# A change to a kernel

A Trainium2 kernel in Tile. Each change is traced through the code before it is run; then its result is given, and at the end why.

## The inputs

From the reference program:

~~~python
D_MODEL = 1024
BATCH = 1
SEQ = 2048
DEPTH = 1
D_MIX = 2 * D_MODEL
D_POOL = D_MIX // 2
D_MLSTM = D_MIX - D_POOL
POOL_WINDOWS = (2, 4, 8, 16)
N_POOL_GROUPS = len(POOL_WINDOWS)
POOL_GROUP_DIM = D_POOL // N_POOL_GROUPS
N_HEADS = 4
HEAD_DIM = D_MLSTM // N_HEADS
QKV_BLOCK = 4
N_QKV_BLOCKS = D_MLSTM // QKV_BLOCK
CONV_WIDTH = 5
CHUNK = 128
N_DIRS = 2
EPS = 1e-6
NEG_INF = -1e30
kernel_name = "hymba_pool_mlstm_bidir_block"
_drawn_inputs = setup_inputs
def setup_inputs(seed: int = 0) -> dict:
    key = jax.random.key(seed)
    ks = jax.random.split(key, 20)
    nrm = jax.random.normal
    f32 = jnp.float32
    x = nrm(ks[0], (BATCH, SEQ, D_MODEL), f32)
    norm_in_g = 1.0 + 0.1 * nrm(ks[1], (DEPTH, D_MODEL), f32)
    w_in = nrm(ks[2], (DEPTH, D_MODEL, 2 * D_MIX), f32) * D_MODEL ** -0.5
    pool_w = nrm(ks[3], (DEPTH, N_POOL_GROUPS, POOL_GROUP_DIM, POOL_GROUP_DIM), f32) * POOL_GROUP_DIM ** -0.5
    pool_scale = 1.0 + 0.1 * nrm(ks[4], (DEPTH, D_POOL), f32)
    conv_w = nrm(ks[5], (DEPTH, CONV_WIDTH, D_MLSTM), f32) * CONV_WIDTH ** -0.5
    conv_b = 0.01 * nrm(ks[6], (DEPTH, D_MLSTM), f32)
    w_q = nrm(ks[7], (DEPTH, N_QKV_BLOCKS, QKV_BLOCK, QKV_BLOCK), f32) * QKV_BLOCK ** -0.5
    w_k = nrm(ks[8], (DEPTH, N_QKV_BLOCKS, QKV_BLOCK, QKV_BLOCK), f32) * QKV_BLOCK ** -0.5
    w_v = nrm(ks[9], (DEPTH, N_QKV_BLOCKS, QKV_BLOCK, QKV_BLOCK), f32) * QKV_BLOCK ** -0.5
    w_gates = nrm(ks[10], (DEPTH, N_DIRS, 3 * D_MLSTM, 2 * N_HEADS), f32) * (3 * D_MLSTM) ** -0.5
    b_i = 0.1 * nrm(ks[11], (DEPTH, N_DIRS, N_HEADS), f32)
    b_f = jnp.linspace(3.0, 6.0, N_HEADS, dtype=f32) + 0.1 * nrm(ks[12], (DEPTH, N_DIRS, N_HEADS), f32)
    b_gates = jnp.concatenate([b_i, b_f], axis=-1)
    mh_norm_w = 1.0 + 0.1 * nrm(ks[13], (DEPTH, D_MLSTM), f32)
    skip_w = 1.0 + 0.1 * nrm(ks[14], (DEPTH, D_MLSTM), f32)
    w_out = nrm(ks[15], (DEPTH, D_MIX, D_MODEL), f32) * D_MIX ** -0.5
    norm_out_g = 1.0 + 0.1 * nrm(ks[16], (D_MODEL,), f32)
    return {"x": x, "norm_in_g": norm_in_g, "w_in": w_in, "pool_w": pool_w, "pool_scale": pool_scale,
            "conv_w": conv_w, "conv_b": conv_b, "w_q": w_q, "w_k": w_k, "w_v": w_v,
            "w_gates": w_gates, "b_gates": b_gates, "mh_norm_w": mh_norm_w, "skip_w": skip_w,
            "w_out": w_out, "norm_out_g": norm_out_g}
def setup_inputs(seed=0):
    import zlib
    import numpy as np
    out = dict(_drawn_inputs(seed))
    spreads = {}
    factors = {'conv_b': 4.176}
    for name, (base, spread) in spreads.items():
        noise = np.random.default_rng([zlib.crc32(name.encode()), seed]).standard_normal(out[name].shape)
        drawn = base * np.exp(spread * noise) if base else spread * noise
        out[name] = __import__('jax').numpy.asarray(drawn.astype(out[name].dtype))
    for name, factor in factors.items():
        out[name] = (out[name] * factor).astype(out[name].dtype)
    return out
~~~

## The kernel

This version passes the check below. Parts that the changes do not touch are left out, as marked.

~~~python
from contextlib import ExitStack
import numpy as np
import concourse.bass as bass
import concourse.tile as tile
from concourse import mybir
from concourse.masks import make_identity
from concourse._compat import with_exitstack
F32 = mybir.dt.float32
F32R = mybir.dt.float32r
AF = mybir.ActivationFunctionType
ALU = mybir.AluOpType
PSUM = bass.MemoryType.PSUM
DRAM = bass.MemoryType.DRAM
P = 128
S = 2048
D = 1024
KT = D // P
NB = 4
BT = S // NB
NH = 4
HD = 256
NC = S // P
E = HD + 2
# ... lines 24 to 27 left out
FIRST = 7 * P
HALO = S // 2 - FIRST + 2
def edge_factors():
    cols = []
    spans = []
    for w in WINDOWS:
        left = (w - 1) // 2
        right = w - 1 - left
# ... lines 36 to 42 left out
def hymba_block(ctx, tc, xT, x, w_in, wpxT, pool_w, bqT, bkT, bvT, bv, w_g, b_g, par, edge, w_out, g_out, out):
    nc = tc.nc
    def open_pool(stack, name, bufs=1, side="left", **kw):
        return stack.enter_context(tc.tile_pool(name=name, bufs=bufs, side=side, reuse_waits="tile", **kw))
    cpool = open_pool(ctx, "cpool")
    dram = ctx.enter_context(tc.tile_pool(name="dram", bufs=1, space=DRAM))
# ... lines 49 to 53 left out
    sz_s = dram.tile([8, P, S], F32, name="sz_s")
# ... lines 55 to 66 left out
    par_sb = cpool.tile([P, 8, 10], F32, name="par_sb")
# ... lines 68 to 72 left out
    ob = open_pool(ctx, "ob", bufs=4)
    pga = ExitStack()
    gap = open_pool(pga, "gap")
    gacc = gap.tile([P, NC, 16], F32, name="gacc")
    bg = gap.tile([P, 16], F32, name="bg")
    def split(src, hi, lo, lo_eng, hi_eng=None):
        if hi_eng is None:
            nc.scalar.copy(hi, src)
        else:
            hi_eng.tensor_copy(hi, src)
        lo_eng.tensor_tensor(lo, src, hi.bitcast(F32), op=ALU.subtract)
    PRODUCTS = ("P1", "P5", "P6", "P2", "P7", "P3", "P4")
    keep = ExitStack()
    kp = open_pool(keep, "kp")
# ... lines 87 to 91 left out
    ap = open_pool(ph1, "ap", side="right")
    psp = open_pool(ph1, "psp", side="right", space=PSUM)
    bstack = {k: ExitStack() for k in reversed(PRODUCTS)}
    bpool = {k: open_pool(stack, f"b{k}", side="right") for k, stack in bstack.items()}
    B, A, raw, sums = {}, {}, {}, {}
    ordered = []
    def pe(ins):
        return tc.keep_in_program_order(ins) if ordered else ins
    def load_raw(u):
# ... lines 101 to 107 stand in the diff
        a11, a12, a21, a22 = w1[:, :4], w1[:, 4:], w2[:, :4], w2[:, 4:]
        x, y, op_ = {"P5": lambda: (a21, a22, ALU.add), "P6": lambda: (sums["P5"], a11, ALU.subtract),
# ... lines 110 to 136 stand in the diff
        if k in ("P1", "P5", "P6"):
            pending.append(lambda: snap(k, ps))
        elif k == "P4":
            pending.append(lambda: put(1, 0, ps, None))
        else:
# ... lines 142 to 149 stand in the diff
            xs[t, kt] = pool.tile([P, BT], F32, name=f"x{t}{kt}")
            nc.sync.dma_start(out=xs[t, kt], in_=xT[2 * p + t][:, kt, :])
    def squares(t, kt):
        sq = ob.tile([P, BT], F32, name="op")
        nc.scalar.activation(sq, xs[t, kt], AF.Square)
        if kt == 0:
            rn[t] = xq[t].tile([P, BT], F32, name=f"rn{t}")
# ... lines 157 to 159 left out
    def norm_sums(pool, t):
        ss = psg.tile([P, 512], F32, name="pg")
        for i in range(4):
            nc.tensor.matmul(ss[:, i:i + 1], lhsT=rn[t][:, i * P:(i + 1) * P], rhs=ones[:, 0:1], start=True, stop=True)
        rs[t] = pool.tile([P, 4], F32, name=f"rs{t}")
        nc.vector.tensor_scalar(rs[t], ss[:, 0:4], 1.0 / D, EPS, op0=ALU.mult, op1=ALU.add)
        nc.gpsimd.tensor_tensor(rs[t], rs[t], mhalf, op=ALU.pow)
    def norm_spread(t):
        rb = psg.tile([P, BT], F32, name="pg")
        for i in range(4):
            nc.tensor.matmul(rb[:, i * P:(i + 1) * P], lhsT=rs[t][:, i:i + 1].to_broadcast([P, P]), rhs=ident,
                             start=True, stop=True)
        nc.scalar.copy(rn[t], rb)
# ... lines 173 to 227 stand in the diff
    def load_maps(p, i):
        mv = mvs[i] = hwp.tile([P, 2, 16 + P], F32, name="mv", bufs=4)
        if p:
# ... lines 231 to 233 left out
        for name, src in (("k", bkT), ("v", bvT)):
            t[name] = hwp.tile([P, P], F32, name=f"bl{name}")
            nc.sync.dma_start(out=t[name], in_=src[i])
        wq = t["q"] = hwp.tile([P, P + 48], F32, name="blq")
# ... lines 238 to 240 left out
    def make_maps(i):
        mv, t = mvs[i], small.pop(i)
# ... lines 243 to 246 left out
        nc.tensor.matmul(pg[:, P + 16:P + 32], lhsT=t["v"], rhs=wq[:, P + 32:], start=True, stop=True)
        nc.scalar.copy(mv[:, 0, :16], pg[:, P:P + 16])
        nc.scalar.mul(mv[:, 0, 16:], pg[:, :P], HD ** -0.5)
# ... lines 250 to 256 stand in the diff
        else:
# ... lines 258 to 268 stand in the diff
    def conv_silu(p, i, a, n):
        c, m = cs[i, a], n * P
        nc.scalar.activation(c[:, :m], c[:, :m], AF.Silu, bias=par_sb[:, i, 5:6])
        nc.sync.dma_start(out=cT_s[i][:, a:a + m], in_=c[:, :m])
    def headwise(p, i, a, n, v):
        h, half, j = i // 2, i % 2, a // P
        src, off, dst = (mxs[i], at(p, a), v_s) if v else (cs.pop((i, a)), 0, kk_s)
        w = P + 2 if v and half else P
        st = sp.tile([P, 4, 16 + P + 2], F32, name="tokst", bufs=3)
        if w > P:
            nc.gpsimd.memset(st[:, :, 16 + P:17 + P], 1.0)
            nc.gpsimd.memset(st[:, :, 17 + P:], 0.0)
        for e2 in range(0, n, 2):
            m = min(2, n - e2)
            ps = psk.tile([P, 2, 16 + P], F32, name="hw")
            for e in range(m):
                o = off + (e2 + e) * P
                nc.tensor.matmul(ps[:, e, :], lhsT=src[:, o:o + P], rhs=mvs[i][:, v], start=True, stop=True)
            nc.scalar.copy(st[:, e2:e2 + m, :16 + P], ps[:, :m])
        gb = gacc[:, j:j + n, :]
        nc.gpsimd.tensor_tensor(gb, gb, st[:, :n, :16], op=ALU.add)
        nc.sync.dma_start(out=dst[h][:, j:j + n, half * P:half * P + w], in_=st[:, :n, 16:16 + w])
        if not v:
            toks[i, a] = st
    def keys_across(p, i, a, n):
        kk = toks.pop((i, a))
        ps = psk.tile([P, BT], F32, name="hw")
        for e in range(n):
            nc.tensor.transpose(ps[:, e * P:(e + 1) * P], kk[:, e, 16:16 + P], ident)
        kkT = sp.tile([P, BT], F32, name="kkTb", bufs=2)
        nc.scalar.copy(kkT[:, :n * P], ps[:, :n * P])
        nc.sync.dma_start(out=kkT_s[i][:, a:a + n * P], in_=kkT[:, :n * P])
    CHUNKS = (((0, 4), (4 * P, 3)), tuple((FIRST + 3 * n * P, 3) for n in range(3)))
    def put_mx(p, u):
        def put(e, t, ps, other):
            i = 2 * u[1] + e
# ... lines 305 to 307 left out
            a = at(p, p * S // 2 + t * BT)
            dst = mxs[i][:, a:a + BT]
            if other is None:
                nc.scalar.copy(dst, ps)
            else:
                nc.vector.tensor_tensor(dst, ps, other, op=ALU.add)
            if p == 0 and t == 1:
                nc.sync.dma_start(out=mt_s[i], in_=mxs[i][:, FIRST:])
        made = set()
        return put
    def put_z(p, u):
        def put(e, t, ps, other):
# ... lines 320 to 336 stand in the diff
                nc.gpsimd.memset(ux[:, W16 + S // 2:], 0.0)
                nc.gpsimd.tensor_copy(sz[:, :W8], szt[:, i])
            else:
                nc.gpsimd.memset(ux[:, W8:W16], 0.0)
        def put(e, t, ps, other):
            if not got:
                begin()
            ux, sz = got
            if e == 0:
# ... lines 346 to 354 stand in the diff
        i = u[1]
        g = i // 2
        win = WINDOWS[g]
        left = (win - 1) // 2
        if p == 0:
            nc.gpsimd.tensor_copy(uxt[:, i], ux[:, S // 2:S // 2 + W16])
            nc.gpsimd.tensor_copy(szt[:, i], sz[:, S // 2:S // 2 + W8])
        n_out = S // 2 + (W8 if p else -W8)
        xv = ux[:, :n_out + 2 * W8] if p else ux[:, W8:W8 + n_out + 2 * W8]
        sv = sz[:, :n_out] if p else sz[:, W8:W8 + n_out]
        tot, span, n = xv, n_out + 2 * W8, 1
# ... lines 366 to 372 stand in the diff
        o = W8 - left
        e0, nl, e1, nr = SPANS[g]
        if p:
            nc.vector.tensor_tensor(tot[:, o + n_out - nr:o + n_out], tot[:, o + n_out - nr:o + n_out],
                                    ed[:, e1:e1 + nr], op=ALU.mult)
        elif nl:
            nc.vector.tensor_tensor(tot[:, o:o + nl], tot[:, o:o + nl], ed[:, e0:e0 + nl], op=ALU.mult)
        nc.vector.scalar_tensor_tensor(xv[:, W8:W8 + n_out], in0=tot[:, o:o + n_out], scalar=1.0 / win,
                                       in1=xv[:, W8:W8 + n_out], op0=ALU.mult, op1=ALU.subtract)
        yield
        nc.vector.scalar_tensor_tensor(sv, in0=xv[:, W8:W8 + n_out], scalar=par_sb[:, i, 6:7], in1=sv,
                                       op0=ALU.mult, op1=ALU.mult)
        a = S // 2 - W8 if p else 0
        nc.sync.dma_start(out=yp_s[i][:, a:a + n_out], in_=sv)
    def gate_rows(gp):
# ... lines 388 to 397 left out
        nc.vector.scalar_tensor_tensor(e, in0=fx2, scalar=-1.0, in1=fx2, op0=ALU.mult, op1=ALU.max)
        nc.scalar.activation(e, e, AF.Exp, scale=-1.0)
# ... lines 400 to 402 left out
        nc.vector.tensor_tensor(z, z, e, op=ALU.mult)
        z2 = gp.tile([P, P], F32, name="z2")
        nc.vector.tensor_tensor(z2, z, z, op=ALU.mult)
        yield
        acc = gp.tile([P, P], F32, name="acc")
        nc.vector.tensor_scalar(acc, z2, 1.0 / 17, 1.0 / 15, op0=ALU.mult, op1=ALU.add)
# ... lines 409 to 414 stand in the diff
        lf = gp.tile([P, NC, 8], F32, name="lf")
        nc.vector.scalar_tensor_tensor(lf.rearrange("p a b -> p (a b)"), in0=acc, scalar=-2.0, in1=fx2,
                                       op0=ALU.mult, op1=ALU.add)
        yield
        lfr = gp.tile([P, 2, NC, 4], F32, name="lfr")
        lir = gp.tile([P, 2, NC, 4], F32, name="lir")
        nc.vector.tensor_copy(lfr[:, 0], lf[:, :, 0:4])
        nc.vector.tensor_copy(lir[:, 0], gacc[:, :, 0:4])
# ... lines 423 to 429 stand in the diff
        pb = psg.tile([P, 512], F32, name="pg")
        nc.tensor.matmul(pb[:, :64], lhsT=le, rhs=lfr2[:, :64], start=True, stop=True)
        nc.tensor.matmul(pb[:, 64:P], lhsT=ge, rhs=lfr2[:, 64:], start=True, stop=True)
        b_tok = gp.tile([P, P], F32, name="b_tok")
        nc.vector.tensor_copy(b_tok, pb[:, :P])
        nc.vector.tensor_tensor(a_tok, lir2, b_tok, op=ALU.subtract)
        yield
# ... lines 437 to 441 left out
        for n in (1, 2, 4, 8, 16, 32, 64):
            g2 = gp.tile([P, P], F32, name="g2", bufs=2)
            nc.vector.tensor_copy(g2, gT)
# ... lines 445 to 450 stand in the diff
        yield
        pr = psg.tile([P, 512], F32, name="pg")
        nc.tensor.matmul(pr[:, 0:1], lhsT=lfr2, rhs=ones[:, 0:1], start=True, stop=True)
# ... lines 454 to 456 left out
        yield
# ... lines 458 to 461 left out
        yield
        mrow = gp.tile([1, 2, NC + 1, 4], F32, name="mrow")
        nc.vector.memset(mrow, 0.0)
        la4 = rows[:, 0].rearrange("p (d s h) -> p d s h", d=2, s=NC)
        ll4 = rows[:, 1].rearrange("p (d s h) -> p d s h", d=2, s=NC)
        glr = gp.tile([1, 2, NC, 4], F32, name="glr")
# ... lines 468 to 473 stand in the diff
        decr = gp.tile([1, 2, NC, 4], F32, name="decr")
        nc.vector.tensor_tensor(decr, mpr, glr, op=ALU.subtract)
        flat = lambda t: t.rearrange("p a b c -> p (a b c)")
        nc.scalar.activation(flat(decr), flat(decr), AF.Exp)
        yield
# ... lines 479 to 485 left out
        yield
        ngl = gp.tile([P, 1], F32, name="ngl")
        nc.vector.tensor_scalar(ngl, mg[:, 1:2], -1.0, None, op0=ALU.mult)
# ... lines 489 to 492 left out
        nc.scalar.activation(wr, gm, AF.Exp, scale=-1.0, bias=mg[:, 0:1])
# ... lines 494 to 496 left out
        yield
# ... lines 498 to 501 left out
        nc.scalar.activation(em_tok, em_tok, AF.Exp, scale=-1.0)
        nc.vector.tensor_copy(ws_tok, pr[:, 2 * P:3 * P])
    events = {}
    def at_slot(g, where, what, *args):
        events.setdefault((g, where), []).append(lambda: what(*args))
    def run_events(g, where):
# ... lines 508 to 547 stand in the diff
    def fold_steps(n):
        for _ in range(n):
            next(folds, None)
    def start_gates():
        nonlocal psg
        pmp.close()
        left["g"] = ExitStack()
        gates["pool"] = open_pool(left["g"], "gp")
        psg = open_pool(left["g"], "psq", bufs=2, space=PSUM)
        gates["rows"] = gate_rows(gates["pool"])
    def gate_step():
        if "rows" in gates and next(gates["rows"], "end") == "end":
# ... lines 560 to 667 stand in the diff
    pga.close()
    cbp = open_pool(ctx, "cbp", bufs=16)
    wst = open_pool(ctx, "wst", bufs=3)
    psu = open_pool(ctx, "psu", space=PSUM)
# ... lines 672 to 681 stand in the diff
        t["kw"] = t["pool"].tile([P, HD], F32, name="kw")
        nc.scalar.activation(t["kw"], t["k"], AF.Copy, scale=ws_tok[:, t["r"]:t["r"] + 1])
    def update(t, prev, pool, name, bufs):
        ps = psu.tile([P, 2, 512], F32, name="upd")
        for m in range(2):
            ms = slice(m * P, (m + 1) * P)
            pe(nc.tensor.matmul(ps[:, m, :E], lhsT=t["kw"][:, ms], rhs=t["v"], start=True, stop=True))
        new = pool.tile([P, 2, E], F32, name=name, bufs=bufs)
        if prev is None:
            nc.vector.tensor_copy(new, ps[:, :, :E])
        else:
            r = t["r"]
            nc.vector.scalar_tensor_tensor(new, in0=prev, scalar=dec_bc[:, r:r + 1], in1=ps[:, :, :E],
                                           op0=ALU.mult, op1=ALU.add)
        return new
    cb, bkv = {}, {}
    def backward(h, j):
        cb[h, j - 1] = update(bkv.pop((h, j)), cb.get((h, j)), cbp, "cb", 16)
    op = go = None
# ... lines 701 to 712 stand in the diff
            backward(*f)
            if firsts and firsts[0] in bkv:
                weigh_keys(bkv[firsts[0]])
    weights, wo, chores = {}, {}, []
    def load_out(half, n, queue=nc.sync):
        staged = []
        def load(kt):
            k0 = half * D + kt * P
            staged.append(wst.tile([P, 512], F32, name="wost"))
            queue.dma_start(out=staged[-1], in_=w_out[k0:k0 + P, n * 512:(n + 1) * 512])
        def parts(kt):
            hi = wo[n].tile([P, 512], F32R, name=f"woh{kt}{n}")
            lo = wo[n].tile([P, 512], F32R, name=f"wol{kt}{n}")
            split(staged[kt], hi, lo, nc.vector)
            weights[half, n].append((hi, lo))
        weights[half, n] = []
        for i in range(10):
            if i < 8:
                chores.append(lambda kt=i: load(kt))
            if i > 1:
                chores.append(lambda kt=i - 2: parts(kt))
    ys = {}
    def load_y(half, j):
        js = slice(j * P, (j + 1) * P)
        y = yp.tile([P, 8, P], F32, name="y", bufs=1)
# ... lines 738 to 740 left out
        def part(k):
            ks = slice(k * 2, k * 2 + 2)
            split(y[:, ks], yh[:, ks], yl[:, ks], nc.vector)
# ... lines 744 to 748 left out
    def out_product(y, half, n, o, nxt, last):
        yh, yl = finish_y(y)
        ps = pso.tile([P, 512], F32, name="po")
        for kt in range(8):
            while len(weights[half, n]) <= kt:
                chores.pop(0)()
            hi, lo = weights[half, n][kt]
# ... lines 756 to 770 left out
    def fillers():
        first = [(0, 0), (0, 1), (1, 0), (1, 1)]
        tiles = [(n, j) for j in range(2, NC - 2) for n in range(2)]
        last = [(n, j + NC - 2) for n, j in first]
        pooled = [(0, *p) for p in first + tiles + last]
        pieces = pooled + [(1, *p) for p in first + [(n, j) for j in range(2, NC) for n in range(2)]]
# ... lines 777 to 782 left out
        for i, (half, n, j) in enumerate(pieces):
# ... lines 784 to 790 left out
            nxt = keys[i + 1:i + (3 if keys[i + 1:i + 2] == keys[i:i + 1] else 2)]
# ... lines 792 to 819 left out
        for _ in range(n):
# ... lines 821 to 823 left out
    def load_step(h, j):
# ... lines 825 to 828 left out
                held[name] = fp.tile([P, 2, 2 * P], F32, name=name, bufs=2 if name == "kkT" else 3)
                nc.sync.dma_start(out=held[name], in_=src[hs, :, ts].rearrange("a p t -> p a t"))
        tj = slice((j % 2) * P, (j % 2 + 1) * P)
        kkT, cT, sz = (held[name][:, :, tj] for name in ("kkT", "cT", "sz"))
# ... lines 833 to 856 left out
            pe(nc.tensor.matmul(sT[:, :P], lhsT=a["kkT"][:, m, :], rhs=a["cT"][:, m, :], start=(m == 0),
                                stop=(m == 1)))
# ... lines 859 to 912 left out
        a["py"] = pss.tile([P, 2, P], F32, name="py")
        for m in range(2):
            pe(nc.tensor.transpose(a["py"][:, m, :], a["hh"][:, m * P:(m + 1) * P], ident))
# ... lines 916 to 925 left out
    def store_step(a, eng):
        h, j, yt = a["h"], a["j"], a["yt"]
        eng.tensor_tensor(yt, yt, a["sz"], op=ALU.mult)
        nc.sync.dma_start(out=ym_s[2 * h:2 * h + 2, :, j * P:(j + 1) * P].rearrange("a p t -> p a t"), in_=yt)
        if h == NH - 1:
            done.append(j)
# ... lines 932 to 936 left out
    def get(s):
        return live.get(s) if 0 <= s < steps else None
    def behind(s):
        h, j = divmod(s, NC)
        return (h + 1, NC - j) if 0 <= h and h + 1 < NH and j else None
    ordered.append(True)
    yp = fp = None
    def room(k):
        nonlocal yp, fp
        if k == 1:
            wo[0] = open_pool(ctx, "wo0")
            load_out(0, 0, nc.scalar)
        elif k == 3:
            yp = open_pool(ctx, "yp", bufs=2)
            ys[0, 0] = load_y(0, 0)
        elif k == 5:
            fp = open_pool(ctx, "fp", bufs=3)
            live[0] = load_step(0, 0)
            live[1] = load_step(0, 1)
        for _ in range(6):
            if chores:
                chores.pop(0)()
# ... lines 959 to 976 stand in the diff
    ph1.close()
    tp = open_pool(ctx, "tp", bufs=2)
    wo[1] = open_pool(ctx, "wo1")
    pb = ExitStack()
    bp = open_pool(pb, "bp", bufs=2, side="right")
    psn = open_pool(ctx, "psn", space=PSUM)
    pss = open_pool(ctx, "pss", space=PSUM)
    V, G = nc.vector, nc.gpsimd
    order = (
        ("store", 3, V), ("denominators_2", 1), ("ratio_0", 1),
# ... lines 987 to 990 left out
        ("exponentials", -1), ("weigh", -2, G), ("normalise_0", 1), ("weigh_scores", -1), ("fill_rest", 0),
# ... lines 992 to 994 left out
    pieces = dict(
# ... lines 996 to 998 left out
        transposes=transpose_step, join=join, store=store_step)
    for n, piece in (("denominators", denominators), ("moments", moments), ("normalise", normalise)):
        pieces.update({f"{n}_{k}": lambda t, *e, k=k, piece=piece: piece(t, k, *e) for k in range(4)})
    backs = dict(back_keys=weigh_keys)
    def run(span):
        for s in span:
            if s == 48:
                pb.close()
# ... lines 1007 to 1068 left out
def kernel(**inputs):
# ... lines 1070 to 1072 left out
    arrays, args = {}, []
    for name, a in _layout(**{k: np.asarray(v) for k, v in inputs.items()}).items():
        a = np.ascontiguousarray(a)
        arrays[f"in_{name}"] = a
        args.append(nc.dram_tensor(f"in_{name}", a.shape, mybir.dt.from_np(a.dtype), kind="ExternalInput").ap())
# ... lines 1078 to 1082 left out
~~~

## The check

Each version is built for the chip and then run in the instruction-level simulator with its race detector on. The run must end, and the outputs must be finite and agree with the reference within bounds. A version can fail by a data race, a semaphore race, a deadlock, NaN or inf, wrong values, a read of memory that it has not written, or a refusal by the build. The simulator fills memory that was never written with NaN and refuses most reads of bytes that still belong to an earlier tile. Tile gives a tile its slot at its first write; tiles of one tag take their slots in the order in which the code first writes them, while other ready work may be reordered; a deadlock over slots is found when the kernel is built.

## Change 1, to the kernel above

~~~diff
--- before.py
+++ after.py
@@ -101,7 +101,7 @@
         kind, i = u
         n = {"m": 16, "z": 24}.get(kind)
         for e, t in enumerate((wp_s[i], w_in[8 + i]) if n is None else (w_in[n + 2 * i], w_in[n + 1 + 2 * i])):
-            raw[u, e] = ap.tile([P, KT, P], F32, name=f"w{e}")
+            raw[u, e] = ap.tile([P, KT, P], F32, name=f"w{e}", bufs=2)
             nc.sync.dma_start(out=raw[u, e], in_=t)
     def sum_a(u, k):
         w1, w2 = raw[u, 0], raw[u, 1]
@@ -110,27 +110,32 @@
                      "P7": lambda: (a11, a21, ALU.subtract), "P3": lambda: (a12, sums["P6"], ALU.subtract)}[k]()
         sums[k] = ap.tile([P, 4, P], F32, name="sum", bufs=3)
         nc.gpsimd.tensor_tensor(sums[k], x, y, op=op_)
-    def prepare_a(u, k):
+    def high_a(u, k):
         v = {"P1": raw[u, 0][:, :4], "P2": raw[u, 0][:, 4:], "P4": raw[u, 1][:, 4:]}
-        hi = ap.tile([P, 4, P], F32R, name=f"ah{k}")
-        lo = ap.tile([P, 4, P], F32R, name=f"al{k}")
-        split(v[k] if k in v else sums[k], hi, lo, nc.vector)
-        A[k] = (hi, lo)
-    banks, snaps, pending = {}, {}, []
+        v = v[k] if k in v else sums[k]
+        hi = ap.tile([P, 4, P], F32R, name="ah", bufs=4)
+        nc.scalar.copy(hi, v)
+        A[u, k] = (hi, v)
+    def low_a(u, k):
+        hi, v = A[u, k]
+        lo = ap.tile([P, 4, P], F32R, name="al", bufs=4)
+        nc.vector.tensor_tensor(lo, v, hi.bitcast(F32), op=ALU.subtract)
+        A[u, k] = (hi, lo)
+    banks, snaps, pending, late = {}, {}, [], []
     def snap(name, ps):
         snaps[name] = ap.tile([P, BT], F32, name=name)
         nc.scalar.copy(snaps[name], ps)
-    def product(k, put, middle):
+    def product(u, k, put, between):
         if k == "P1":
             banks["y"] = psp.tile([P, BT], F32, name="psy", bufs=2)
         bank = "x" if k == "P2" else "z" if k in ("P5", "P3") else "y"
         if k in ("P5", "P2"):
             banks[bank] = psp.tile([P, BT], F32, name=f"ps{bank}")
         ps, first = banks[bank], k in ("P1", "P5", "P2")
-        (ah, al), (bh, bl) = A.pop(k), B[k]
+        (ah, al), (bh, bl) = A.pop((u, k)), B[k]
         for q in range(4):
-            if q == 2:
-                middle()
+            if q:
+                between(q)
             for n, (l, r) in enumerate(((ah, bh), (ah, bl), (al, bh))):
                 pe(nc.tensor.matmul(ps, lhsT=l[:, q, :], rhs=r[:, q, :], start=(first and q == 0 and n == 0),
                                     stop=(q == 3 and n == 2), skip_group_check=not first))
@@ -142,8 +147,12 @@
             e, t, other = {"P2": (0, 0, "P1"), "P7": (1, 1, "P5"), "P3": (0, 1, "P6")}[k]
             pending.append(lambda: put(e, t, ps, snaps[other]))
     def read_banks():
+        last = late[:]
+        late.clear()
         while pending:
             pending.pop(0)()
+        for what in last:
+            what()
     xs, rn, rs, xq = {}, {}, {}, {}
     def load_x(pool, p, t):
         for kt in range(KT):
@@ -173,55 +182,68 @@
     def scale_x(t, kt):
         nc.vector.scalar_tensor_tensor(xs[t, kt], in0=xs[t, kt], scalar=par_sb[:, kt, 9:10], in1=rn[t], op0=ALU.mult,
                                        op1=ALU.mult)
-    def prepare_b(k):
+    def block(k, q):
+        return xs[{"P7": 1, "P3": 1}.get(k, 0), q + (4 if k in ("P2", "P3", "P4") else 0)]
+    def sum_b(k, eng):
+        for q in range(4):
+            x11, x12, x21, x22 = xs[0, q], xs[1, q], xs[0, 4 + q], xs[1, 4 + q]
+            x, y = {"P5": (x12, x11), "P6": (x22, x11), "P7": (x22, x12), "P4": (x21, x11)}[k]
+            eng.tensor_tensor(block(k, q), x, y, op=ALU.subtract)
+    def high_b(k):
         hi = bpool[k].tile([P, 4, BT], F32R, name=f"bh{k}")
         lo = bpool[k].tile([P, 4, BT], F32R, name=f"bl{k}")
         for q in range(4):
-            x11, x12, x21, x22 = xs[0, q], xs[1, q], xs[0, 4 + q], xs[1, 4 + q]
-            v = {"P1": x11, "P5": x11, "P6": x11, "P2": x21, "P7": x12, "P3": x22, "P4": x21}[k]
-            if k in ("P5", "P6", "P7", "P4"):
-                x, y = {"P5": (x12, x11), "P6": (x22, x11), "P7": (x22, x12), "P4": (x21, x11)}[k]
-                (nc.vector if k in ("P5", "P6") else nc.gpsimd).tensor_tensor(v, x, y, op=ALU.subtract)
-            split(v, hi[:, q], lo[:, q], nc.vector)
+            nc.scalar.copy(hi[:, q], block(k, q))
         B[k] = (hi, lo)
-    plan = [("m", i) for i in range(4)] + [("z", 0)] + [("p", i) for i in range(8)] + [("z", i) for i in range(1, 4)]
+    def low_b(k):
+        hi, lo = B[k]
+        for q in range(4):
+            nc.vector.tensor_tensor(lo[:, q], block(k, q), hi[:, q].bitcast(F32), op=ALU.subtract)
+    plan = [("m", 0), ("z", 0), ("m", 1), ("z", 1), ("m", 2), ("m", 3), *(("p", i) for i in range(8)), ("z", 2), ("z", 3)]
     pmp = ExitStack()
     psk = open_pool(pmp, "psk", bufs=3, space=PSUM)
     psg = open_pool(pmp, "psg", space=PSUM)
-    def fold(g):
-        pwh = fop.tile([P, 2, HD], F32R, name="pwh")
-        pwl = fop.tile([P, 2, HD], F32R, name="pwl")
-        for ct in range(2):
-            pw = fop.tile([P, HD], F32, name="wt", bufs=3)
-            nc.sync.dma_start(out=pw, in_=pool_w[g][:, ct, :])
-            split(pw, pwh[:, ct, :], pwl[:, ct, :], nc.gpsimd)
-        wts = {}
-        def load(kt):
-            wts[kt] = fop.tile([P, 2, P], F32, name="wt", bufs=3)
-            nc.sync.dma_start(out=wts[kt], in_=wpxT[g][:, :, kt * P:(kt + 1) * P])
-        def parts(kt):
-            wh = fop.tile([P, 2, P], F32R, name="wh", bufs=2)
+    def fold():
+        pws, wts, whs, pss_ = {}, {}, {}, {}
+        pieces = [(g, kt) for g in range(4) for kt in range(KT)]
+        def load(g, kt):
+            if kt == 0:
+                pw = fop.tile([P, 2, HD], F32, name="pw")
+                nc.sync.dma_start(out=pw, in_=pool_w[g])
+                pws[g] = pw
+            wts[g, kt] = fop.tile([P, 2, P], F32, name="wt", bufs=4)
+            nc.sync.dma_start(out=wts[g, kt], in_=wpxT[g][:, :, kt * P:(kt + 1) * P])
+        def high(g, kt):
+            wh = fop.tile([P, 2, P], F32R, name="wh", bufs=3)
             wl = fop.tile([P, 2, P], F32R, name="wlf", bufs=2)
-            split(wts.pop(kt), wh, wl, nc.gpsimd)
-            return wh, wl
-        load(0)
-        load(1)
-        nxt = parts(0)
-        yield
-        for kt in range(KT):
-            wh, wl = nxt
-            if kt + 2 < KT:
-                load(kt + 2)
-            if kt + 1 < KT:
-                nxt = parts(kt + 1)
-            ps = psk.tile([P, 2, P], F32, name="hw")
+            nc.scalar.copy(wh, wts[g, kt])
+            whs[g, kt] = wh, wl
+            if kt == 0:
+                pwh = fop.tile([P, 2, HD], F32R, name="pwh")
+                pwl = fop.tile([P, 2, HD], F32R, name="pwl")
+                pws[g] = pws[g], pwh, pwl
+        def low(g, kt):
+            wh, wl = whs[g, kt]
+            nc.gpsimd.tensor_tensor(wl, wts.pop((g, kt)), wh.bitcast(F32), op=ALU.subtract)
+            if kt == 0:
+                pw, pwh, pwl = pws[g]
+                split(pw, pwh, pwl, nc.gpsimd)
+        def multiply(g, kt):
+            wh, wl = whs.pop((g, kt))
+            _, pwh, pwl = pws[g]
+            ps = pss_[g, kt] = psk.tile([P, 2, P], F32, name="hw")
             for ct in range(2):
                 for n, (l, r) in enumerate(((wh, pwh), (wh, pwl), (wl, pwh))):
                     nc.tensor.matmul(ps, lhsT=l[:, ct, :], rhs=r[:, ct, :], start=(ct == 0 and n == 0),
                                      stop=(ct == 1 and n == 2))
+        def store(g, kt):
             st = fop.tile([P, 2, P], F32, name="st")
-            nc.scalar.copy(st, ps)
+            nc.scalar.copy(st, pss_.pop((g, kt)))
             nc.scalar.dma_start(out=wp_s[2 * g:2 * g + 2, :, kt, :].rearrange("c p n -> p c n"), in_=st)
+        for t in range(-3, len(pieces) + 1):
+            for lag, what in ((-3, load), (1, store), (0, multiply), (-1, low), (-2, high)):
+                if 0 <= t - lag < len(pieces):
+                    what(*pieces[t - lag])
             yield
     mvs, mxs, cs, small, toks = {}, {}, {}, {}, {}
     mxp = sp = hwp = zp = None
@@ -250,7 +272,7 @@
         nc.scalar.copy(mv[:, 1, :16], pg[:, P + 16:P + 32])
         nc.sync.dma_start(out=mv_s[i], in_=mv)
     def new_mx(p, i):
-        mx = mxs[i] = mxp.tile([P, (HALO if p else 2) + S // 2 + (2 if p else 0)], F32, name="mx", bufs=3)
+        mx = mxs[i] = mxp.tile([P, (HALO if p else 2) + S // 2 + (2 if p else 0)], F32, name="mx", bufs=4)
         if p:
             nc.sync.dma_start(out=mx[:, :HALO], in_=mt_s[i])
             nc.gpsimd.memset(mx[:, HALO + S // 2:], 0.0)
@@ -258,11 +280,12 @@
             nc.gpsimd.memset(mx[:, :2], 0.0)
     def at(p, t):
         return t - FIRST + 2 if p else t + 2
+    def conv_first(p, i, a, n):
+        m, o = n * P, at(p, a) - 2
+        c = cs[i, a] = sp.tile([P, 4 * P], F32, name="c", bufs=3)
+        nc.scalar.activation(c[:, :m], mxs[i][:, o:o + m], AF.Copy, scale=par_sb[:, i, 0:1])
     def conv(p, i, a, n):
-        mx, m = mxs[i], n * P
-        c = cs[i, a] = sp.tile([P, 4 * P], F32, name="c", bufs=3)
-        o = at(p, a) - 2
-        nc.vector.tensor_scalar(c[:, :m], mx[:, o:o + m], par_sb[:, i, 0:1], None, op0=ALU.mult)
+        mx, m, c, o = mxs[i], n * P, cs[i, a], at(p, a) - 2
         for t in range(1, 5):
             nc.vector.scalar_tensor_tensor(c[:, :m], in0=mx[:, o + t:o + t + m], scalar=par_sb[:, i, t:t + 1],
                                            in1=c[:, :m], op0=ALU.mult, op1=ALU.add)
@@ -320,17 +343,19 @@
             sz = ob.tile([P, BT], F32, name="op")
             if other is not None:
                 nc.vector.tensor_tensor(sz, ps, other, op=ALU.add)
-            nc.scalar.activation(sz, ps if other is None else sz, AF.Silu)
             a = p * S // 2 + t * BT
-            nc.scalar.dma_start(out=sz_s[2 * u[1] + e][:, a:a + BT], in_=sz)
+            def rest():
+                nc.scalar.activation(sz, ps if other is None else sz, AF.Silu)
+                nc.sync.dma_start(out=sz_s[2 * u[1] + e][:, a:a + BT], in_=sz)
+            rest() if other is None else late.append(rest)
         return put
     W16, W8 = 16, 8
     def put_p(p, u):
         i = u[1]
         got = []
         def begin():
-            ux = zp.tile([P, W16 + S // 2 + W8], F32, name="ux")
-            sz = zp.tile([P, W8 + S // 2], F32, name="sz")
+            ux = zp.tile([P, W16 + S // 2 + W8], F32, name="ux", bufs=1)
+            sz = zp.tile([P, W8 + S // 2], F32, name="sz", bufs=1)
             got.extend((ux, sz))
             if p:
                 nc.gpsimd.tensor_copy(ux[:, :W16], uxt[:, i])
@@ -346,9 +371,11 @@
                 nc.vector.tensor_tensor(ux[:, W16 + t * BT:W16 + (t + 1) * BT], ps, other, op=ALU.add)
             else:
                 dst = sz[:, W8 + t * BT:W8 + (t + 1) * BT]
-                if other is not None:
+                if other is None:
+                    nc.scalar.activation(dst, ps, AF.Silu)
+                else:
                     nc.vector.tensor_tensor(dst, ps, other, op=ALU.add)
-                nc.scalar.activation(dst, ps if other is None else dst, AF.Silu)
+                    late.append(lambda: nc.scalar.activation(dst, dst, AF.Silu))
         return put, got
     def pool(p, u, got):
         ux, sz = got
@@ -366,7 +393,7 @@
         while n < win:
             span -= n
             nxt = zp.tile([P, S // 2 + 3 * W8], F32, name="win")
-            (nc.gpsimd if n < 4 else nc.vector).tensor_tensor(nxt[:, :span], tot[:, :span], tot[:, n:n + span],
+            (nc.gpsimd if n < (2, 4, 2, 2)[g] else nc.vector).tensor_tensor(nxt[:, :span], tot[:, :span], tot[:, n:n + span],
                                                               op=ALU.add)
             tot, n = nxt, 2 * n
             yield
@@ -409,6 +436,8 @@
         for n in (13, 11, 9, 7, 5, 3, 1):
             nc.vector.tensor_tensor(acc, acc, z2, op=ALU.mult)
             nc.vector.tensor_scalar(acc, acc, 1.0 / n, None, op0=ALU.add)
+            if n == 7:
+                yield
         yield
         nc.vector.tensor_tensor(acc, acc, z, op=ALU.mult)
         nc.vector.tensor_scalar(fx2, fx2, 0.0, None, op0=ALU.min)
@@ -423,7 +452,8 @@
         for j in range(NC):
             nc.vector.tensor_copy(lfr[:, 1, NC - 1 - j, :], lf[:, j, 4:8])
             nc.gpsimd.tensor_copy(lir[:, 1, NC - 1 - j, :], gacc[:, j, 4:8])
-        yield
+            if j % 5 == 4:
+                yield
         lfr2 = lfr.rearrange("p a b c -> p (a b c)")
         lir2 = lir.rearrange("p a b c -> p (a b c)")
         yield
@@ -445,6 +475,8 @@
             nc.vector.tensor_tensor(g2[:64, n:], gT[:64, n:], gT[:64, :P - n], op=ALU.max)
             nc.vector.tensor_tensor(g2[64:, :P - n], gT[64:, :P - n], gT[64:, n:], op=ALU.max)
             gT = g2
+            if n in (2, 16):
+                yield
         yield
         la = gp.tile([P, 1], F32, name="la")
         nc.vector.reduce_max(la, aT, axis=mybir.AxisListType.X)
@@ -468,6 +500,8 @@
         for s in range(NC):
             nc.vector.tensor_tensor(glr[:, :, s, :], mrow[:, :, s, :], la4[:, :, s, :], op=ALU.max)
             nc.vector.tensor_tensor(mrow[:, :, s + 1, :], glr[:, :, s, :], ll4[:, :, s, :], op=ALU.add)
+            if s % 6 == 5:
+                yield
         yield
         mpr = gp.tile([1, 2, NC, 4], F32, name="mpr")
         nc.vector.tensor_copy(mpr, mrow[:, :, :NC, :])
@@ -508,40 +542,47 @@
         for e in events.pop((g, where), ()):
             e()
     SLOTS, UNITS = len(PRODUCTS), len(plan)
-    SUMS = {3: "P5", 4: "P6", 5: "P7", 6: "P3"}
-    NEXT = {3: ("P1",), 4: ("P5",), 5: ("P6", "P2"), 6: ("P7",)}
-    OWN = {0: "P3", 1: "P4"}
+    LAST = 10
     puts = {}
+    def order(U):
+        return ("P1", "P2", "P5", "P6", "P7", "P3", "P4") if U == 0 else PRODUCTS
+    def weights_of(g, what, *ks):
+        U, k = divmod(g, SLOTS)
+        if U < 2 * UNITS:
+            k = order(U)[k]
+            if not ks or k in ks:
+                what(plan[U % UNITS], k)
+    def begin_a(g):
+        weights_of(g, sum_a, "P5", "P6", "P7", "P3")
     def slot(g):
         U, k = divmod(g, SLOTS)
         p, n = divmod(U, UNITS)
-        u, nxt = plan[n], plan[(n + 1) % UNITS] if U + 1 < 2 * UNITS else None
+        u = plan[n]
         run_events(g, "top")
         if k == 0:
             puts[U] = (put_mx if u[0] == "m" else put_z)(p, u) if u[0] != "p" else pooled[p, n][0]
+        if k == 5 and U + 2 < 2 * UNITS:
+            load_raw(plan[(n + 2) % UNITS])
+        begin_a(g + 4)
         read_banks()
-        if k in OWN:
-            prepare_a(u, OWN[k])
-        if nxt and k == 1:
-            load_raw(nxt)
-        if nxt and k in SUMS:
-            sum_a(nxt, SUMS[k])
-            for x in NEXT[k]:
-                prepare_a(nxt, x)
+        weights_of(g + 2, low_a)
+        weights_of(g + 3, high_a)
         run_events(g, "pre")
-        product(PRODUCTS[k], puts[U], lambda: run_events(g, "mid"))
+        product(u, order(U)[k], puts[U], lambda q: run_events(g, q))
+        if U == 0 and order(U)[k] == "P2":
+            events.setdefault((4, "pre"), []).insert(0, pending.pop())
         run_events(g, "end")
     left = {}
     def open_m(p):
         nonlocal mxp, sp, hwp
         pm = left["m"] = ExitStack()
-        hwp = open_pool(pm, "hwp", bufs=2, side="right")
+        hwp = open_pool(pm, "hwp", bufs=2)
         mxp = open_pool(pm, "mxp")
         sp = open_pool(pm, "sp")
     def open_z():
         nonlocal zp
         left["z"] = ExitStack()
-        zp = open_pool(left["z"], "pp", bufs=2)
+        zp = open_pool(left["z"], "pp", bufs=2, side="right")
     def open_x(t):
         left["x", t] = ExitStack()
         xq[t] = open_pool(left["x", t], f"xq{t}")
@@ -560,108 +601,120 @@
             del gates["rows"]
             left["g"].close()
     gates, pooled = {}, {}
+    BEGIN = (tuple(7 + 7 * n // 2 for n in range(16)), tuple(7 + 7 * n // 3 for n in range(24)))
     for p in range(2):
         G = p * UNITS * SLOTS
-        for n in range(4):
-            g = G + (n + 1) * SLOTS
-            chunks = [(i, *c) for i in (2 * n, 2 * n + 1) for c in CHUNKS[p]]
-            for s, c in zip(range(6) if p else (0, 1, 3, 5), chunks):
-                at_slot(g + s, "pre", conv, p, *c)
-                at_slot(g + s + 1, "pre", conv_silu, p, *c)
-                at_slot(g + s + 2, "mid", headwise, p, *c, 0)
-                at_slot(g + s + 2, "end", headwise, p, *c, 1)
-                at_slot(g + s + 3, "mid", keys_across, p, *c)
+        ms = [n for n, u in enumerate(plan) if u[0] == "m"]
+        chunks = [(i, *c) for i in range(8) for c in CHUNKS[p]]
+        for s, c in zip(BEGIN[p], chunks):
+            at_slot(G + s, "pre", conv_first, p, *c)
+            at_slot(G + s + 1, "pre", conv, p, *c)
+            at_slot(G + s + 2, "pre", conv_silu, p, *c)
+            at_slot(G + s + 3, 2, headwise, p, *c, 0)
+            at_slot(G + s + 4, 2, headwise, p, *c, 1)
+            at_slot(G + s + 5, 2, keys_across, p, *c)
+        for n, unit in enumerate(ms):
             for e in range(2):
-                at_slot(g - SLOTS + 4 + e, "pre", load_maps, p, 2 * n + e)
+                at_slot(G + unit * SLOTS + 4 + e, "pre", load_maps, p, 2 * n + e)
                 if p == 0:
-                    at_slot(g - 1 + e, "end", make_maps, 2 * n + e)
+                    at_slot(G + unit * SLOTS + 6 + e, "end", make_maps, 2 * n + e)
         at_slot(G + 4, "top", open_m, p)
-        g = G + 5 * SLOTS + 2
+        g = G + BEGIN[p][-1] + 7
         at_slot(g, "top", lambda: left["m"].close())
         if p == 0:
-            at_slot(g, "top", lambda: fos.close())
             at_slot(g, "top", open_x, 0)
-        at_slot(g, "top", open_z)
-        if p:
+        else:
             at_slot(g, "top", start_gates)
-            for s in range(24):
+            for s in range(27):
                 at_slot(g + s, "end", gate_step)
-        for n in range(5, 13):
-            pooled[p, n] = put_p(p, plan[n])
-            steps_ = pool(p, plan[n], pooled[p, n][1])
-            for s in range(6):
-                at_slot(G + (n + 1) * SLOTS + s, "pre", next, steps_, None)
+        at_slot(G + 6 * SLOTS + 4, "top", open_z)
+        for n, u in enumerate(plan):
+            if u[0] == "p":
+                pooled[p, n] = put_p(p, u)
+                steps_ = pool(p, u, pooled[p, n][1])
+                for s, calls in enumerate(((1, 0, 1, 1), (2, 0, 1, 1), (1, 1, 2, 1), (1, 1, 2, 2))[u[1] // 2]):
+                    for _ in range(calls):
+                        at_slot(G + (n + 1) * SLOTS + s, "pre", next, steps_, None)
         if p == 0:
-            at_slot(G + 13 * SLOTS + 6, "top", lambda: left["z"].close())
+            at_slot(G + 14 * SLOTS + 4, "top", lambda: left["z"].close())
     E0 = UNITS * SLOTS
     at_slot(E0 - 42, "pre", lambda: load_x(xq[0], 1, 0))
+    at_slot(E0 - 20, "top", open_x, 1)
+    at_slot(E0 - 20, "pre", lambda: load_x(xq[1], 1, 1))
     for kt in range(KT):
-        at_slot(E0 - 35 + kt // 2, "pre", squares, 0, kt)
-        at_slot(E0 - 30 + kt // 2, "pre", scale_x, 0, kt)
-        at_slot(E0 - 12 + kt // 2, "pre", squares, 1, kt)
-        at_slot(E0 - 7 + kt // 4, "pre", scale_x, 1, kt)
-    at_slot(E0 - 31, "mid", lambda: norm_sums(xq[0], 0))
-    at_slot(E0 - 31, "end", norm_spread, 0)
-    at_slot(E0 - 15, "top", open_x, 1)
-    at_slot(E0 - 15, "pre", lambda: load_x(xq[1], 1, 1))
-    at_slot(E0 - 9, "end", lambda: norm_sums(xq[1], 1))
-    at_slot(E0 - 8, "end", norm_spread, 1)
-    for k, s in zip(PRODUCTS, (1, 3, 4, 5, 7, 9, 10)):
-        at_slot(E0 - 7 + s, "pre", prepare_b, k)
+        at_slot(E0 - 38 + kt, "pre", squares, 0, kt)
+        at_slot(E0 - 28 + kt, "pre", scale_x, 0, kt)
+        at_slot(E0 - 16 + kt // 2, "pre", squares, 1, kt)
+        at_slot(E0 - 10 + kt // 2, "pre", scale_x, 1, kt)
+    at_slot(E0 - 30, 2, lambda: norm_sums(xq[0], 0))
+    at_slot(E0 - 30, "end", norm_spread, 0)
+    at_slot(E0 - 12, 2, lambda: norm_sums(xq[1], 1))
+    at_slot(E0 - 12, "end", norm_spread, 1)
+    V, G = nc.vector, nc.gpsimd
+    for s, what, *args in ((-6, high_b, "P1"), (-5, low_b, "P1"), (-5, sum_b, "P5", V), (-4, high_b, "P5"),
+                           (-3, low_b, "P5"), (-3, sum_b, "P6", V), (-2, high_b, "P6"), (-1, low_b, "P6"),
+                           (-2, sum_b, "P7", G), (-1, high_b, "P2"), (0, low_b, "P2"), (0, high_b, "P7"),
+                           (1, low_b, "P7"), (1, sum_b, "P4", G), (1, high_b, "P3"), (2, low_b, "P3"),
+                           (2, high_b, "P4"), (3, low_b, "P4")):
+        at_slot(E0 + s, "pre", what, *args)
     def close_x():
         left["x", 1].close()
         left["x", 0].close()
     events[E0 + 4, "top"].insert(0, close_x)
     events[4, "top"].insert(0, close_x)
     fos = ExitStack()
-    fop = open_pool(fos, "fop")
-    folds = (None for g in range(4) for _ in fold(g))
-    for s in range(6):
-        at_slot(s, "end", fold_steps, 2)
-    for s in (7, 8, 12, 13, 14, 15, 19, 20):
-        at_slot(s, "end", fold_steps, 2)
+    fop = open_pool(fos, "fop", side="right")
+    folds = fold()
+    events[4, "top"].insert(0, lambda: (fold_steps(40), fos.close()))
     warm = psg.tile([P, 512], F32, name="pg")
     for i in range(11):
         nc.tensor.matmul(warm[:, :P], lhsT=ones, rhs=ones, start=True, stop=True)
     schedule = tc.manual_schedule(engines={ENG.PE, ENG.DVE, ENG.Activation, ENG.Pool})
     with schedule:
-        fold_steps(1)
         open_x(0)
         open_x(1)
         load_x(xq[0], 0, 0)
         load_raw(plan[0])
+        fold_steps(3)
         load_x(xq[1], 0, 1)
         for kt in range(KT):
             squares(0, kt)
-            fold_steps(1)
         norm_sums(xq[0], 0)
+        fold_steps(1)
         norm_spread(0)
-        prepare_a(plan[0], "P1")
-        for k in ("P5", "P6", "P7"):
-            sum_a(plan[0], k)
+        for g in range(4):
+            begin_a(g)
+        weights_of(0, high_a)
+        weights_of(1, high_a)
         for kt in range(4):
             scale_x(0, kt)
-        prepare_b("P1")
+        high_b("P1")
+        weights_of(0, low_a)
+        low_b("P1")
+        for kt in range(4, KT):
+            scale_x(0, kt)
+        high_b("P2")
+        weights_of(1, low_a)
+        low_b("P2")
+        fold_steps(2)
+        weights_of(2, high_a)
         for kt in range(KT):
             squares(1, kt)
-        norm_sums(xq[1], 1)
-        norm_spread(1)
-        fold_steps(2)
-        for kt in range(4):
-            scale_x(1, kt)
-        for k in ("P5", "P6", "P2", "P7"):
-            prepare_a(plan[0], k)
-        sum_a(plan[0], "P3")
-        for s, what in enumerate((("P5",), ("P6",), ("P2", "P7"), ("P3", "P4"))):
-            if s == 0:
-                rest = [lambda kt=kt, t=t: scale_x(t, kt) for kt in range(4, KT) for t in range(2)]
-            for k in what:
-                at_slot(s, "pre", prepare_b, k)
-        for e in reversed(rest):
-            events[0, "pre"].insert(1, e)
+        at_slot(1, "pre", lambda: norm_sums(xq[1], 1))
+        at_slot(1, "end", norm_spread, 1)
+        at_slot(1, "end", fold_steps, 6)
+        at_slot(1, "end", load_raw, plan[1])
+        for s, what, *args in (*((2, scale_x, 1, kt) for kt in range(4)), (2, fold_steps, 2), (2, sum_b, "P5", V),
+                               (2, high_b, "P5"), (2, low_b, "P5"), *((2, scale_x, 1, kt) for kt in range(4, KT)),
+                               (2, sum_b, "P7", G), (2, sum_b, "P6", V), (2, high_b, "P6"), (2, low_b, "P6"),
+                               (2, sum_b, "P4", G), (2, high_b, "P7"), (2, low_b, "P7"),
+                               (3, high_b, "P3"), (3, low_b, "P3"), (3, high_b, "P4"), (3, low_b, "P4")):
+            at_slot(s, "pre", what, *args)
+        at_slot(2, "end", fold_steps, 6)
+        at_slot(3, "end", fold_steps, 6)
         nc.sync.dma_start(out=bg, in_=b_g.partition_broadcast(P))
         nc.gpsimd.tensor_copy(gacc, bg[:, None, :].broadcast_to([P, NC, 16]))
-        for g in range(2 * E0 - 15):
+        for g in range(2 * E0 - LAST):
             slot(g)
     left["z"].close()
     keep.close()
@@ -672,10 +725,10 @@
     pso = open_pool(ctx, "pso", bufs=2, space=PSUM)
     def row(d, j, h):
         return j * 4 + h if d == 0 else 64 + (NC - 1 - j) * 4 + h
-    def load_kv(pool, d, h, j):
-        k = pool.tile([P, HD], F32, name="kk", bufs=2)
+    def load_kv(pool, d, h, j, more=0):
+        k = pool.tile([P, HD], F32, name="kk", bufs=2 + more)
         nc.sync.dma_start(out=k, in_=kk_s[h][:, j, :])
-        v = pool.tile([P, E], F32, name="v", bufs=3)
+        v = pool.tile([P, E], F32, name="v", bufs=3 + more)
         nc.sync.dma_start(out=v, in_=v_s[h][:, j, :])
         return dict(k=k, v=v, r=row(d, j, h), pool=pool)
     def weigh_keys(t):
@@ -701,12 +754,12 @@
     firsts = [(0, j) for j in range(NC - 1, 0, -1)]
     pb = ExitStack()
     bp = open_pool(pb, "bz", bufs=2, side="right")
-    for f in firsts[:2]:
-        bkv[f] = load_kv(bp, 1, *f)
+    for f in firsts[:4]:
+        bkv[f] = load_kv(bp, 1, *f, 2)
     def next_backward():
         if firsts:
-            if len(firsts) > 2:
-                bkv[firsts[2]] = load_kv(bp, 1, *firsts[2])
+            if len(firsts) > 4:
+                bkv[firsts[4]] = load_kv(bp, 1, *firsts[4], 2)
             f = firsts.pop(0)
             if "kw" not in bkv[f]:
                 weigh_keys(bkv[f])
@@ -959,18 +1012,17 @@
         if k == 4:
             finish_y(ys[0, 0])
     with tc.manual_schedule(engines={ENG.PE, ENG.DVE, ENG.Activation, ENG.Pool}):
-        for g in range(2 * E0 - 15, 2 * E0):
+        for g in range(2 * E0 - LAST, 2 * E0 - LAST + 4):
+            for where in ("pre", 1, 2, 3):
+                at_slot(g, where, next_backward)
+        for g in range(2 * E0 - LAST, 2 * E0):
             k = g - (2 * E0 - SLOTS)
             if k < 0:
                 slot(g)
-                next_backward()
-                next_backward()
                 continue
+            slot(g)
             if k == 0:
-                while firsts:
-                    next_backward()
                 pb.close()
-            slot(g)
             bstack[PRODUCTS[k]].close()
             room(k)
         read_banks()
~~~

### Trace

1. Hunks in diff order.
- `load_raw`: tags `w0`, `w1` go to `bufs=2`.
- `prepare_a` becomes `high_a`/`low_a`; tags `ah`, `al` with `bufs=4` replace seven pairs; `A` is keyed `(u, k)`; `late` is new.
- `product`: takes `u`, calls `between(q)` for q = 1..3. `read_banks` runs the older `late` last.
- `prepare_b` becomes `block`, `sum_b`, `high_b`, `low_b`. `plan` is reordered.
- `fold` becomes one pipeline over 32 pieces; tags `pw`, `wt`(4), `wh`(3), `wlf`(2).
- `mx` goes to `bufs=4`; the first conv tap moves to ACT.
- `put_z`, `put_p`: the Silu is delayed; `ux`, `sz` get `bufs=1`; `pool` moves some window adds.
- `gate_rows`: more yields.
- `slot`, `order`, `open_m` (`hwp` now on the left), `open_z` (now on the right), all event slots, prologue, backward loads, tail.

2. A side. `begin_a(g + 4)`, `low_a` at g+2, `high_a` at g+3, product at g. For `ah`, slot g holds pieces g..g+3, four tiles; piece g+4 is written in slot g+1, after product(g). Four buffers suffice. `sum` with `bufs=3`: P3 at k=1 takes P5's place, whose last reader is `low_a` at k=-1. P5 of the next unit at k=4 takes P6's, last read at k=1 by P3's sum. Both fit.

3. Raw weights. `if k == 5 and U + 2 < 2 * UNITS` loads over unit U's tiles. The last reader of U's raw is `low_a` of P4 (index 6), issued at k=4. U=1 is loaded at slot 1 "end" and first read at slot 4. For ("p",0), plan index 6, the load is at slot 33; folds end at slot 4 "top". The order holds.

4. Products in unit 0 run P1, P2, P5, P6, P7, P3, P4. P2 uses bank x, P5 opens z, P6 adds onto y after P1's snap, issued in slot 1. P2's put is popped and placed first in `(4, "pre")`, after `open_m` at (4,"top"), with `snaps["P1"]` still unit 0's. Bank x is next written at slot 10. PSUM is psp 4 + psk 3 + psg 1 = 8 banks, as allowed. No fault.

5. B side, second pass, E0=112. P1's old use is slot 105, `high_b("P1")` is 106. P5: 106, then 108. P6: 107, then 110. P2: 108, then 111. P4: 111, then 114. First new uses are 112, 113, 114, 115 ... 118, with lows at 107, 109, 111, 112 ... 115. In place: `low_b P1` precedes `sum_b P5` in the same slot; `sum_b P7` at -2 follows P5's sum at -3-2; P4's sum at 1 follows `low_b P2` at 0. Correcting the P7 remark: P5's sum stands at -5, P7's at -2, still in order.

6. Fold. For piece i: load i-3, high i-2, low i-1, multiply i, store i+1. `wlf` of i+2 is written at step i+1, after multiply(i). `pwh` of group g+1 is written in low, listed after the last multiply of group g. There are 36 steps, and `fold_steps(40)` finishes them before `fos.close()`.

7. Mixing chunks. `BEGIN[0]` = 7, 10, 14, ..., 56, 59. mx6 is made at slot 39 over mx2, whose last `headwise` is 24+4=28. mx7 at 40 over mx3, last 35. In pass 1 these are 29 and 36. `tokst`: K at s+3, V at s+4, next K at s+5, next V at s+6 after `keys_across` at s+5. Three buffers serve. The pool is closed at 66 in pass 0 and 67 in pass 1; the last chunk ends at 64 or 65.

8. Late Silu. P7's `sz` is finished one slot later, with at most P3's tile and two `squares` between: four `op` tiles. The final `read_banks()` runs P3's `rest`. Pooled `sz` is complete before `pool` starts at the next unit's "pre".

9. Gates. placeholder

10. Which pools are open together? Before, `left["m"].close()` stood at G+37 in the same slot as `open_z`, so the two never overlapped. Now `at_slot(G + 6 * SLOTS + 4, "top", open_z)` is slot 46 and `left["m"].close()` is slot 66. Both stand for 20 slots. Does this fit? Bytes per partition:
- ap: w0/w1 4 x 4096 = 16384; sum 6144; ah 8192; al 8192; three snaps 6144: 45056.
- B: 14 x 8192 = 114688. Together 159744.
- zp on the right: ux 4192, sz 4128, win 2 x 4192: 16704. Right side 176448.
- hwp in pass 0: mv 4 x 1152 = 4608, blk 1024, blv 1024, blq 2 x 704 = 1408: 8064.
- mxp: 4 x 4128 (4104 padded) = 16512.
- sp: c 6144, tokst 3 x 2336 = 7008, kkTb 4096: 17248.
- ob: 4 x 2048 = 8192.
Sum: 176448 + 8064 + 16512 + 17248 + 8192 = 226464.

11. Long-lived tiles seen in code: par_sb 320, ones 512, ident 512, gacc 1024, bg 64, uxt 8 x 16 x 4 = 512, szt 256: 3200. Total 229664. The Trainium skill's SBUF page gives 224 KiB active per partition, 229376 bytes, so this is over by 288; without padding `mx` it is still over by 192. `ws_tok` and `dec_bc` are read after `pga.close()` and after the `gp` pool closes, so they need room in a longer-lived pool, about 1024 more; the edge table `ed` adds some. Their declarations are left out.

12. Is the method sound on the passing code? Its mixing peak: ap 49152 + B 114688 + fop 12288 + ob 8192 + hwp 8064 + mxp 3 x 4128 + sp 17248 = 222016; with 3200 it is 225216. That exceeds the skill's 208 KiB after scratch, so the full 16 KiB scratch is evidently not reserved here, but it lies under 229376 with about 4 KiB for the unseen constants. The new sum is 4448 higher, which uses up that room.

13. Pass 1, same overlap: hwp perhaps only mv 4608, mxp 4 x 4640 = 18560; 176448 + 4608 + 18560 + 17248 + 8192 + 3200 = 228256, plus ws_tok, dec_bc and others, again at or over the limit.

14. Other places. `load_kv` with `more=2` comes after z and keep are closed. `next_backward` events sit in slots 214-217, 12 or more calls before `pb.close()` at 217: 4 x 4 = 16 calls cover 15 firsts, with the last slot below k=0 being 216, and slot 217 run before the close. Fine.

15. Weighing: orders, rings and algebra close. The overlap of the mixing pools with `pp` at slots 46-66 exceeds the partition by a few hundred bytes to about 2 KiB, on printed tiles alone. The forecast is a refusal for lack of SBUF space, met when the build places the pools; the doubt lies in the tight margin and in the unseen pool contents.

Verdict before the run: the build refuses it (chance of passing: 27 in 100).

### Result

The version was refused by the build.

~~~text
ValueError: Not enough space for pool "pp" with 16.3125 kb per partition, max_allocated=0 in MemoryType.SB. There was 12.71875 kb per partition left
  Pool allocated at kernel.py:46
  line 1132, in kernel: hymba_block(tc, *args, out)
~~~

## Trying a fix

Steps 10 and 11 found this overlap; the size of the shortage differs. "pp" needs 16.3125 kb, their 16704 bytes, with 12.71875 kb, 13024 bytes, left: 3680 short. Tag `w0` needs only one 4096-byte buffer if its next load follows k=1, while `mx` at three would stall mx7.

~~~diff
--- before.py
+++ after.py
@@ -98,10 +98,11 @@
     def pe(ins):
         return tc.keep_in_program_order(ins) if ordered else ins
-    def load_raw(u):
+    def load_raw(u, halves=(0, 1)):
         kind, i = u
         n = {"m": 16, "z": 24}.get(kind)
         for e, t in enumerate((wp_s[i], w_in[8 + i]) if n is None else (w_in[n + 2 * i], w_in[n + 1 + 2 * i])):
-            raw[u, e] = ap.tile([P, KT, P], F32, name=f"w{e}", bufs=2)
-            nc.sync.dma_start(out=raw[u, e], in_=t)
+            if e in halves:
+                raw[u, e] = ap.tile([P, KT, P], F32, name=f"w{e}", bufs=1 + e)
+                nc.sync.dma_start(out=raw[u, e], in_=t)
     def sum_a(u, k):
         w1, w2 = raw[u, 0], raw[u, 1]
@@ -562,6 +563,8 @@
         if k == 0:
             puts[U] = (put_mx if u[0] == "m" else put_z)(p, u) if u[0] != "p" else pooled[p, n][0]
+        if k == 2 and U + 1 < 2 * UNITS:
+            load_raw(plan[(n + 1) % UNITS], (0,))
         if k == 5 and U + 2 < 2 * UNITS:
-            load_raw(plan[(n + 2) % UNITS])
+            load_raw(plan[(n + 2) % UNITS], (1,))
         begin_a(g + 4)
         read_banks()
@@ -704,5 +707,5 @@
         at_slot(1, "end", norm_spread, 1)
         at_slot(1, "end", fold_steps, 6)
-        at_slot(1, "end", load_raw, plan[1])
+        at_slot(1, "end", load_raw, plan[1], (1,))
         for s, what, *args in (*((2, scale_x, 1, kt) for kt in range(4)), (2, fold_steps, 2), (2, sum_b, "P5", V),
                                (2, high_b, "P5"), (2, low_b, "P5"), *((2, scale_x, 1, kt) for kt in range(4, KT)),
~~~

The saving leaves 17120 bytes for 16704, 416 spare. In every unit the last reads of `w0` are issued by k=1, the P3 sum and at latest P2's low part, and the next unit reads it first at k=4, so a load at k=2 fits. `w1` keeps two buffers. In the second pass `mx` grows by 2048 bytes, which the absent `bl` tiles likely outweigh. Remaining risk: a fault later in the build or a value fault that the refusal hid. Chance of passing: 72 in 100.

The patched version passed the check.

The run confirms that `w0` with one buffer frees room enough in both passes and that the reuse passes the race detector; the version was not run on a chip. It cures the fault: `ap` really takes 4096 bytes less. Given up is part of the prefetch: `w0` of the next unit is issued two slots before its first read, not six. The `bl` tiles' absence in pass 1 remains a guess at left-out lines.

## Why change 1 failed

The deciding rule is the builder's: pools open at one moment must fit the partition together, each with its own bytes. What protected the lines before was the shared slot G+37, where `left["m"].close()` ran ahead of `open_z`, so `pp` could take the room of the mixing pools. Pass 0 is traced first, so its opening likely raised the error; the message does not name the pass.

On a chip. The build refuses this version, so no program exists and nothing reaches a chip.

The trace in hindsight. Steps 10 and 11 decided it: `pp` stands beside the mixing pools from slot 46 to 66. The sums 226464, 229664 and 228256 recount correctly.

Step 15 is false in "a few hundred bytes to about 2 KiB": the shortfall was 3680. Against 229376 bytes, 216352 were taken, 3392 more than the 212960 listed without `pp`.

Steps 11, 12 and 13 rested in part on left-out tiles and guesses ("about 1024 more", "perhaps only mv").

The result bears out the inference of step 12. With 208 KiB as the limit, 199968 bytes would have been taken, fewer than the tiles listed, so this build did not hold the full 16 KiB scratch back from these pools. Step 9's doubt about omitted yields is closed by the patched version, which passed.

To carry over. When a change moves the opening of a pool to a slot before another's close, add up all pools open together at that slot in bytes, in each pass, and include the tags whose `bufs` grew.
